# A change to a kernel

A Trainium2 kernel in raw Bass. Each change is traced through the code before it is run; then its result is given, and at the end why.

## The inputs

From the reference program:

~~~python
D_MODEL = 1024
BATCH = 1
SEQ = 512
DEPTH = 1
NSA_HEADS = 8
NSA_KV_GROUPS = 2
NSA_HEAD_DIM = 64
CMP_LEN = 32
CMP_STRIDE = 16
CMP_HIDDEN = 128
SLC_LEN = 64
N_SELECT = 16
WINDOW = 512
Q_BLOCK = 128
FORCE_SCORE = 1e4
HGRN_HEADS = 4
HGRN_KEY_DIM = 128
HGRN_VAL_DIM = 128
HGRN_CHUNK = 64
D_FF = -(-8 * D_MODEL // (3 * 256)) * 256
RMS_EPS = 1e-6
NSA_WIDTH = NSA_HEADS * NSA_HEAD_DIM
NSA_KV_WIDTH = NSA_KV_GROUPS * NSA_HEAD_DIM
HGRN_KEY_WIDTH = HGRN_HEADS * HGRN_KEY_DIM
HGRN_VAL_WIDTH = HGRN_HEADS * HGRN_VAL_DIM
MIX_WIDTH = NSA_WIDTH + HGRN_VAL_WIDTH
IN_SIZES = (NSA_WIDTH,) + (NSA_KV_WIDTH,) * 6 + (3 * NSA_HEADS, HGRN_KEY_WIDTH, HGRN_KEY_WIDTH, HGRN_VAL_WIDTH, HGRN_VAL_WIDTH)
IN_WIDTH = sum(IN_SIZES)
DEPTH_2 = 2
HEAD_DIM = 64
ROPE_THETA = 10000.0
BLOCK = 128
NORM_EPS = 1e-6
NEG_INF = -1e30
DA_HEADS = D_MODEL // (2 * HEAD_DIM)
DA_QK = DA_HEADS * 2 * HEAD_DIM
DA_V = DA_HEADS * 2 * HEAD_DIM
WINDOW_2 = 128
SW_HEADS = D_MODEL // HEAD_DIM
def setup_inputs(seed=0):
    out = dict(first_inputs(seed))
    for name, value in second_inputs(seed + 1).items():
        if name != "x":
            out[name + "_2"] = value
    return out
def setup_inputs(seed=0):
    import zlib
    import numpy as np
    out = dict(_drawn_inputs(seed))
    spreads = {}
    factors = {'norm_mix': 2.956,
     'q_norm': 8.0,
     'k_norm': 8.0,
     'hgrn_o_norm': 5.601,
     'norm_ffn': 3.302,
     'attn_norm_2': 3.063,
     'ffn_norm_2': 3.749,
     'da_q_norm_2': 6.359,
     'da_k_norm_2': 6.313,
     'da_subln_2': 4.28,
     'kv_norm_2': 8.0,
     'k_norm_2': 8.0,
     'sw_q_norm_2': 8.0,
     'sw_sinks_2': 195.788}
    for name, (base, spread) in spreads.items():
        noise = np.random.default_rng([zlib.crc32(name.encode()), seed]).standard_normal(out[name].shape)
        drawn = base * np.exp(spread * noise) if base else spread * noise
        out[name] = jnp.asarray(drawn.astype(out[name].dtype))
    for name, factor in factors.items():
        out[name] = (out[name] * factor).astype(out[name].dtype)
    return out
~~~

## The kernel

This version passes the check below. Parts that the changes do not touch are left out, as marked.

~~~python
from contextlib import ExitStack
import numpy as np
import concourse.bass as bass
from concourse import mybir
F = mybir.dt.float32
R = mybir.dt.float32r
BF = mybir.dt.bfloat16
I32 = mybir.dt.int32
U8 = mybir.dt.uint8
ALU = mybir.AluOpType
ACT = mybir.ActivationFunctionType
AX = mybir.AxisListType
# ... lines 13 to 15 left out
CH = 1024
NR, NW = 5, 4
C_ID, C_BO, C_ON, C_MC, C_VA, C_INV, C_EPS, C_HPI, C_SG, C_RM = 0, 128, 256, 384, 512, 516, 517, 518, 519, 576
C_N = 576 + 512
G_MIX, G_FFN, G_AT0, G_AT1, G_F0, G_F1, G_KV = 0, 8, 16, 24, 32, 40, 48
G_Q, G_KS, G_KW, G_DQ, G_DK, G_SUB, G_SQ, G_SK, G_HO = 56, 57, 58, 59, 60, 61, 62, 63, 64
G_LB, G_PK, G_PV, G_KC, G_SINK, G_LAM = 65, 73, 105, 137, 201, 217
G_N = 480
# ... lines 24 to 28 left out
def stages():
    out, u = {}, 0
    def add(name, units, n, x, ready, banks, **more):
        nonlocal u
        out[name] = Stage(name, u, n, x, ready, banks, **more)
        u += units
    def ffn(f, x, y, ready):
        m0 = k0 = 0
        for part, n in enumerate(PARTS):
# ... lines 38 to 42 left out
    add("in", 8, 8, "a", "h0", (0, 1, 2))
    add("vg", 4, 4, "a", "h0", (4, 5, 6, 7), ncols=280, per=2)
    add("hv", 4, 4, "a", "h0", (0, 1, 2, 3), ncols=512, per=2)
    add("h3", 12, 12, "a", "h0", (0, 1))
    add("wo", 8, 8, "a", "h1", (0, 1, 2))
    ffn("f1", "b", "a", "h2")
# ... lines 49 to 60 stand in the diff
    def __init__(self, engines):
        self.free = {e: 0 for e in engines}
        self.queue = {e: {} for e in engines}
        self.end, self.order, self.taken, self.now, self.n = {}, [], {}, 0, 0
        self.unit = 0
    def known(self, step, end):
        self.end[step] = end
    def add(self, engine, step, ns, *after, kind=None, first=0, lands=0, take=None):
        after = [a for a in after if a]
        q = self.queue[engine].setdefault(kind or step[0], [])
        q.append((step, ns, after, first, lands, take, self.n))
        self.n += 1
    def ready(self, item):
        step, ns, after, first, lands, take, n = item
# ... lines 75 to 83 left out
    def pick(self, engine):
        best = None
        for q in self.queue[engine].values():
# ... lines 87 to 91 left out
            first = q[0][3]
            if first == "split":
                first = -1 if q[0][0][1] <= self.unit + 1 else 2
# ... lines 95 to 122 left out
    def run(self):
        self.weigh()
        ends, idle = list(self.end.values()), 0
        while any(q for e in self.queue.values() for q in e.values()):
# ... lines 127 to 141 left out
            step, ns, after, first, lands, take, n = item
# ... lines 143 to 155 left out
def plan(ST, n_units):
    o = Order(("PE", "ACT", "DVE", "POOL", "SP"))
    last = {}
    for name, st in ST.items():
        for m in range(st.n):
            if st.per:
                if m < 8 // st.per:
# ... lines 163 to 174 stand in the diff
        for c in range(2):
            o.add("ACT", ("hi", s, c), 520, ("ld", s), s >= NW and last[s - NW], kind="hi", first="split")
        for c in range(2):
            o.add("DVE", ("lo", s, c), 620, ("hi", s, c), kind="lo", first="split")
    def evacuated(name, m):
        if name in ("in",):
            return ("xcv", m) if m < 2 else ("qn", "in", m)
        if name in ("vg", "hv", "vs"):
            return ({"vg": "e_vgv", "hv": "e_hvv", "vs": "e_vsv"}[name], m)
        if name in ("dv0", "dv1"):
            return ("e_dvv", m + 4 * int(name[2]))
        if name == "h3":
            return ("e_hv1", m)
        if name in ("qk", "ks", "sq"):
            return ("qn", name, m)
        if name[0] == "f" and name[2] == "g":
            return ("e_guv", name[0:2], int(name[3]), m)
        return ("resv", name, m)
    def bank_before(name, m):
        st = ST[name]
        first = {"in": [None] * 3, "vg": [None] * 4, "hv": [evacuated("in", 6), evacuated("in", 7), evacuated("in", 5),
                                                            ("nr", "in", 7)],
                 "h3": [("e_hvv", 0), ("e_hvv", 1)], "wo": [("hrsa", "h", 3), ("hrsa", "h", 3), ("ex", "n", 63)],
# ... lines 198 to 209 stand in the diff
        if m >= n_b:
            return evacuated(name, m - n_b)
        f, part = name[0:2], int(name[3])
        before = f"{f}g{part}" if name[2] == "d" else f"{f}d{part - 1}"
        return evacuated(before, m + ST[before].n - n_b)
    def operand(name, k):
# ... lines 216 to 218 left out
        return {"h0": ("xhv", k), "h1": ("mixv", k), "h2": ("rscv", "wo", k), "h3": ("rscv", "f1d2", k),
                "h4": ("omlv", "do", k), "h5": ("rscv", "do", k), "h6": ("rscv", "f2d2", k), "h7": ("xqv", k),
                "h8": ("omlv", "so", k), "h9": ("rscv", "so", k)}[st.ready]
    def dense(name, take=None, early=False):
        st = ST[name]
        if st.per:
            for ul in range(8 // st.per):
                u = st.u0 + ul
                for t in range(4 * st.per):
                    k, i = ul * st.per + t // 4, t % 4
                    half = (t // 4 + 1) * st.ncols > (st.per * st.ncols // 2 + 1) // 2 * 2
                    o.add("PE", ("tri", name, u, t), 3 * (st.ncols + 32) * 10 // 24, ("lo", u, int(half)),
                          operand(name, k), k == 0 and bank_before(name, i), u > 0 and t == 4 * st.per - 1 and last[u - 1],
                          kind=("tri", u), first=0 if early else 4 + u, take=take if k == 0 and i == 3 else None)
# ... lines 233 to 268 left out
    def head_norm(a, h, after, old=None):
# ... lines 270 to 283 left out
    def lazy(j):
# ... lines 285 to 287 left out
        o.add("ACT", ("lz3a", j), 1250, ("lz2v", j), first=-1)
        o.add("ACT", ("lz5a", j), 450, ("lz4", j))
    def softmax(a, n, wide, after, first, ready, prior):
# ... lines 291 to 293 left out
        for i in range(n):
# ... lines 295 to 297 left out
            if a == "d":
                o.add("PE", ("sc", a, i), 5 * w // 3 + 350, *after(i), ("ex", a, i - 1) if i else first)
            elif i % 2 == 0:
                o.add("PE", ("sc", a, i), 5 * w // 3 + 350, *after(i), ("ex", a, i - 2) if i else first)
            o.add("DVE", ("mx", a, i), two * (100 + w), ("sc", a, i if a == "d" else i // 2 * 2))
            o.add("ACT", ("ex", a, i), two * (320 + w * 7 // 10), ("mx", a, i),
                  ("tn", a, i - ring) if i >= ring else ("c_tp", i) if a == "n" else None)
            o.add("DVE", ("wt", a, i), (500 + 2 * w if a == "d" else 300 + w), ("ex", a, i), ready(i))
# ... lines 306 to 308 left out
                used = ("vl", a, i // 2 * 2 - 3) if i >= 4 else None
            else:
                used = ("vl", *chain[g - 2]) if g >= 66 else ("vl", "n", 63)
# ... lines 312 to 320 stand in the diff
    for k in range(10):
        o.add("DVE", ("ropev", k), 1300, ("pos_in",), kind="rope", first=3)
    o.add("DVE", ("sinv",), 500, ("ropev", 9), kind="rope", first=3)
    o.add("ACT", ("sina",), 4500, ("sinv",))
    dense("in")
    for m in range(2):
        o.add("DVE", ("xcv", m), 620, of("in", m), ("lz3a", 0))
# ... lines 328 to 330 left out
    for i in range(4):
        o.add("DVE", ("e_vgv", i), 700, of("vg", i), ("lz5a", 0))
# ... lines 333 to 337 left out
    for kv in range(2):
# ... lines 339 to 343 left out
        o.add("ACT", ("c_gea", kv), 3600, ("c_hid", kv, 3), ("zerosg",), *((("c_k1", 1), ("c_k1a", 1), ("rs", "in", 7), ("lz5a", 0)) if kv else ()))
# ... lines 345 to 476 left out
    for q in range(16):
# ... lines 478 to 490 left out
        if q % 2:
            o.add("ACT", ("omca", "so", pair), 500, ("vl", "s", q), pair >= 2 and ("omlv", "so", pair - 2))
            o.add("ACT", ("omha", "so", pair), 520, ("omca", "so", pair), last[ST["vs"].u0 + 1])
            o.add("DVE", ("omlv", "so", pair), 620, ("omha", "so", pair))
    dense("so")
    residual("so", "h9", 5)
# ... lines 497 to 502 left out
    def wait_ge(self, sem, value):
        if value > self.had.get(id(sem), 0):
            self.e.wait_ge(sem, value)
            self.had[id(sem)] = value
# ... lines 507 to 511 left out
NAMES = (
    "a_chain v_chain g_chain wh wl unit tm_p "
    "st_sq st_acc lz_a lz_e2 lz_pe lz_rst lz_ln lz_c oph op ff_o ff_up ff_y ff_hi ff_act "
    "in_o vg_o hv_o h3_o h3_t h3_v wo_o dv_o qk_o do_o ks_o vs_o sq_o so_o "
    "nm_sq nm_st nm_nr nm_rs nm_cs nm_q sw0 sw1 ks0 ks1 rope_v rope_a kt gain ci zeros zp "
    "gt_v gt_a gt lam_v lam_a lam lb_v lb_a lb ns "
# ... lines 518 to 524 stand in the diff
    def sbt(name, cols, dt=F):
        return ctx.enter_context(nc.sbuf_tensor(name, [128, cols], dt))
    with ctx:
        XT = sbt("XT", 8 * T)
        hx_only = ExitStack()
        HH = hx_only.enter_context(nc.sbuf_tensor("HH", [128, 8 * T], R))
        HL = hx_only.enter_context(nc.sbuf_tensor("HL", [128, 8 * T], R))
# ... lines 532 to 535 left out
        RAW = raw_only.enter_context(nc.sbuf_tensor("RAW", [128, NR * CH], F))
        raw_only.close()
        WL = sbt("WL", NR * CH, R)
# ... lines 539 to 546 left out
        P1 = first_only.enter_context(nc.sbuf_tensor("P1", [128, 38 * T], F))
        first_only.close()
        PX = sbt("PX", 22 * T)
        GH = sbt("GH", 8 * T, R)
        GL = sbt("GL", 8 * T, R)
# ... lines 552 to 554 left out
        GP = sbt("GP", G_N)
# ... lines 556 to 558 left out
        bank = [ctx.enter_context(nc.psum_tensor(f"bank{i}", [128, 512], F))[:, :] for i in range(8)]
        S = {name: ctx.enter_context(nc.semaphore("s_" + name)) for name in NAMES}
# ... lines 561 to 569 left out
        raw = cut(RAW, NR, CH)
        whs = cut(WH, NW, CH)
        wls = cut(WL, NR, CH)
        hi = {"a": cut(HH, 8), "b": cut(GH, 8)}
        lo = {"a": cut(HL, 8), "b": cut(GL, 8)}
        xt = cut(XT, 8)
# ... lines 576 to 581 stand in the diff
        qtt = [p1(4 + p, T) for p in range(4)]
        VP, PTC = p1(10, 2 * T), p1(14, 2 * T)
        vp = VP.rearrange("p (i b c) -> p i b c", i=4, b=4)
        OM, HV = p1(16, 4 * T), p1(20, 4 * T)
# ... lines 586 to 592 left out
        ra, rk, ri = pb[0:3]
        e2 = [pb[3]] + [CF[:, C_RM:C_RM + T]] * 5
# ... lines 595 to 598 left out
        p_n, p_d, p_s = pb[0:4], pb[0:4] + [hx[7], hx[15]], pb[0:4]
        pts_n, pts = pb[4:6] + tmp[4:6], pb[4:6]
        kw = PX[:, 0:5 * T].rearrange("p (k t) -> p k t", k=4)
        VW = PX[:, 10 * T:12 * T].rearrange("p (i k c) -> p i k c", i=4, k=4)
        pts_s = pb[4:6] + [PX[:, (12 + k) * T:(13 + k) * T] for k in range(2)]
# ... lines 604 to 613 left out
        units = []
# ... lines 615 to 625 left out
        def halves(s):
            n = units[s].shape[1]
            half = (n // 2 + 1) // 2 * 2
            return (0, half), (half, n)
        OP = {f"h{v}": 8 * v for v in range(10)}
        FF = {"f1": 0, "f2": 68, "f3": 136}
        FA = {"f1": 0, "f2": 22, "f3": 44}
        NM = {"in": -2, "qk": 6, "ks": 22, "sq": 24}
# ... lines 634 to 637 left out
        OUT = {n: n + "_o" for n in ("in", "vg", "hv", "h3", "wo", "qk", "do", "ks", "vs", "sq", "so")}
        OUT |= {"dv0": "dv_o", "dv1": "dv_o"}
        LAST = {n: s.u0 + s.n for n, s in ST.items()}
        NEXT = {"wo": "h2", "f1d2": "h3", "do": "h5", "f2d2": "h6", "so": "h9"}
# ... lines 642 to 644 left out
        FREE = {"h1": LAST["h3"], "h2": 0, "h3": LAST["f1g2"], "h4": LAST["f1d2"], "h5": LAST["qk"],
                "h6": LAST["f2g2"], "h7": LAST["f2d2"], "h8": ST["vs"].u0 + 2, "h9": LAST["sq"],
                "f1": (LAST["wo"], LAST["f1d0"], LAST["f1d1"]), "f2": (LAST["do"], LAST["f2d0"], LAST["f2d1"]),
                "f3": (LAST["so"], LAST["f3d0"], LAST["f3d1"])}
        PRE = {("hv", 0): ("in_o", 7), ("hv", 1): ("in_o", 8), ("hv", 2): ("in_o", 6), ("vg", 0): None,
               ("h3", 0): ("hv_o", 1), ("h3", 1): ("hv_o", 2), ("wo", 2): ("ex", 64),
               ("f1g0", 0): ("wo_o", 7), ("f1g0", 1): ("wo_o", 8), ("f1g0", 2): ("ex", 64), ("f1g0", 3): ("ex", 64),
# ... lines 652 to 662 stand in the diff
                AR[("wi", *at) if name == "wi" else ("hst", at[1]) if name == "hst" else (name, *at)] = n % 2
                n += 1
        def out_of(st):
# ... lines 666 to 670 left out
        def stacked(g):
            return f"ks{g % 2}", 64
        def rotated(st, m):
            if st == "ks":
                return tmp[m % 2]
            return qw[m % 4] if st == "sq" else (kd if m % 2 else qd)[m // 2 % 4]
        block = ctx.enter_context(nc.Block())
        @block.sync
        def _(e):
            p = Engine(e, None)
            def load(s):
                if s >= n_units:
# ... lines 683 to 689 stand in the diff
                    e.dma_start(W2, D["cmp_w2"]).then_inc(S["w2"], 16)
            def swap(st, m):
                g = NM[st] + m - 6
# ... lines 693 to 695 left out
                for a in range(0, 128, 32):
                    b = a + 32 if a % 64 == 0 else a - 32
                    e.dma_start(tmp[4 + m % 2][a:a + 32, :],
                                tmp[2 + m % 2][b:b + 32, :]).then_inc(S[f"sw{m % 2}"], 16)
# ... lines 700 to 706 left out
                        e.dma_start(kw[64 * half:64 * half + 64, 2 * m + c, 128:640],
                                    rotated(st, m)[64 * c:64 * c + 64, :]).then_inc(sem, 16)
            def load_x(m):
# ... lines 710 to 726 stand in the diff
                    steps[name](*at)
            for m in range(8):
                p.wait_ge(S["ff_o"], FF["f3"] + 60 + m + 1)
                e.dma_start(out[:, m, :], xt[m]).then_inc(S["outs"], 16)
            p.wait_ge(S["outs"], 8 * 16)
# ... lines 732 to 737 stand in the diff
                    p.wait_ge(S[nb_free[0][0]], nb_free[0][1])
                nb_free[0] = (sem, value)
            def ar_bank(sem, value):
# ... lines 741 to 744 left out
                return bank[k]
            def tri(name, u, t):
                st = ST[name]
                w_h, w_l = whs[u % NW], wls[u % NR]
                if st.per:
                    kk, i = t // 4, t % 4
                    p.wait_ge(S["wl"], 2 * u + 1 + int((kk + 1) * st.ncols > halves(u)[0][1]))
                    k = (u - st.u0) * st.per + kk
                    b = bank[st.banks[i]][:, 0:st.ncols]
# ... lines 754 to 757 left out
                    p.wait_ge(S["op"], OP[st.ready] + k + 1)
                    c, tok = kk * st.ncols, slice(i * 128, (i + 1) * 128)
                    x_h, x_l = hi[st.x][k][:, tok], lo[st.x][k][:, tok]
# ... lines 761 to 770 left out
                p.wait_ge(S["wl"], 2 * u + 1 + int((k + 1) * 128 > halves(u)[0][1]))
# ... lines 772 to 784 left out
                else:
                    p.wait_ge(S["op"], OP[st.ready] + k + 1)
# ... lines 787 to 792 left out
            def lazy_sum(j):
                p.wait_ge(S["cf"], 16)
                p.wait_ge(S["st_acc"], 8 * (j + 1))
                norm_bank("lz_e2", j + 1)
                e.matmul(nb, ones, ACC[:, :], start=True, stop=True).then_inc(S["lz_a"], 1)
            def lazy_column(j):
# ... lines 799 to 803 left out
            def qst(st, m):
# ... lines 805 to 807 left out
                e.matmul(nb, bones, sqb[1], start=True, stop=True).then_inc(S["nm_st"], 1)
            def c_hid(kv, q):
                p.wait_ge(S["c_xb"], 8 * (kv + 1))
                p.wait_ge(S["w1k" if kv == 0 else "w1v"], 16)
# ... lines 812 to 820 left out
            def c_k1(g):
                p.wait_ge(S["c_ge"], 4)
                p.wait_ge(S["w2"], 16)
# ... lines 824 to 829 left out
            def c_k2(g):
# ... lines 831 to 835 left out
                e.transpose(bank[7][:, 0:32], KCT[0:32, :], ident[0:32, 0:32]).then_inc(S["c_ktp"], 1)
# ... lines 837 to 867 left out
            def score_bank(s):
                if s % 64 >= 3:
                    p.wait_ge(S["ex"], s - 2)
                elif s < 64:
                    first = (("c_m", 8), ("c_m", 8), ("hv_o", 3))[s]
                    p.wait_ge(S[first[0]], first[1])
                elif s < 128:
                    p.wait_ge(S["dv_o"], {4: 1, 5: 2, 2: 7}[(4, 5, 2)[s % 3]])
                else:
                    p.wait_ge(S["vs_o"], 2)
                    p.wait_ge(S["ex"], 128)
                return scb[s % 3]
            def scores(s, q, k, mask, mcol, n):
                two = score_bank(s), score_bank(s + 1)
                p.wait_ge(S["cb"], 16)
# ... lines 883 to 888 left out
            def sc(a, n):
# ... lines 890 to 900 left out
                else:
# ... lines 902 to 905 left out
                    p.wait_ge(S["cb"], 16)
# ... lines 907 to 1008 left out
            def wi(h, i):
# ... lines 1010 to 1019 left out
                done.then_inc(S["hg_wi"], 1)
# ... lines 1021 to 1027 left out
            def ov(h, n):
                at, s = hx[4 * (h % 2) + 3], hx[12 + (3 * h + n - 1) % 2]
                p.wait_ge(S["hg_wc"], 3 * h + n)
# ... lines 1031 to 1034 left out
                done.then_inc(S["hg_ov"], 1)
            def hst(a, h):
# ... lines 1037 to 1043 left out
                e.matmul(b, ones, sqb[0], start=True, stop=True).then_inc(S["hn_st"], 1)
            steps = {"tri": tri, "lz1": lazy_sum, "lz4": lazy_column, "qst": qst, "c_hid": c_hid, "c_k1": c_k1, "c_k2": c_k2,
                     "c_v": c_v, "c_sc": c_sc, "c_tp": c_tp, "sc": sc, "tn": tn, "vl": vl, "base": base, "lmm": lmm,
                     "wi": wi, "ob0": ob0, "ov": ov, "hst": hst}
            for name, *at in PLAN:
                if name in steps:
                    steps[name](*at)
        @block.scalar
        def _(e):
            p = Engine(e, S["a_chain"])
            def table(name):
# ... lines 1055 to 1069 stand in the diff
                g = {"h2": 8, "h3": 16, "h5": 24, "h6": 32, "h9": 40}[nxt] + m
                p.wait_ge(S[sem], base + ST[st].m0 + m + 1)
                p.wait_ge(S["st_acc"], g)
                if nxt in ("h2", "h5"):
                    p.wait_ge(S["hn"], 4 if nxt == "h2" else 12)
                e.activation(sqb[0], xt[m], ACT.Square).then_inc(S["st_sq"], 1)
            def lazy_row(j):
                s = tmp[2]
                p.wait_ge(S["lz_e2"], j + 1)
                p.then(e.activation(s, e2[j], ACT.Ln, scale=1.0 / EPS))
                p.settle()
                e.activation(RST[:, :], s, ACT.Exp, scale=-0.5).then_inc(S["lz_rst"], 1)
            def lazy_column(j):
                c = LBT[:, 24:28]
                p.wait_ge(S["lz_pe"], j + 1)
                e.activation(c, nb[:, 0:8:2], ACT.Ln, bias=eps, scale=1.0 / 1024).then_inc(S["lz_ln"], 1)
                p.wait_ge(S["lz_ln"], j + 1)
                e.activation(c, c, ACT.Exp, scale=-0.5).then_inc(S["lz_c"], 1)
            def sin():
                p.wait_ge(S["rope_v"], 1)
                e.activation(RSN[:, :], ra, ACT.Sin, scale=CF[:, C_SG:C_SG + 1]).then_inc(S["rope_a"], 1)
                p.then(e.activation(rk, ra, ACT.Abs))
                p.settle()
                e.activation(RC[:, :], rk, ACT.Sin, scale=-1.0, bias=CF[:, C_HPI:C_HPI + 1]).then_inc(S["rope_a"], 1)
                table("ln")
            def qsq(st, m):
# ... lines 1096 to 1100 left out
                e.activation(sqb[1], bank[b], ACT.Square).then_inc(S["nm_sq"], 1)
            def rs(st, m):
# ... lines 1103 to 1107 left out
                e.activation(r, r, ACT.Exp, scale=-0.5).then_inc(S["nm_rs"], 1)
            def kt(st, m):
                p.wait_ge(S["in_o"], m + 1)
                for k in range(4):
                    g_, half = k // 2, k % 2
                    e.activation(ktt[m - 2][g_][64 * half:64 * half + 64, :],
                                 tmp[2 + m % 2][64 * g_:64 * g_ + 64, :], ACT.Copy).then_inc(S["kt"], 1)
            def e_vg(i):
                g = GT[:, i * 24:(i + 1) * 24]
                p.wait_ge(S["gt_v"], i + 1)
                e.activation(g, g, ACT.Exp, scale=-1.0).then_inc(S["gt_a"], 1)
# ... lines 1119 to 1128 left out
            def c_k1(g):
# ... lines 1130 to 1135 left out
                p.then(e.activation(SM[0:32, o + 1:o + 2], SM[0:32, o:o + 1], ACT.Ln, bias=eps[0:32, :],
                                    scale=1.0 / 64))
                p.settle()
                e.activation(SM[0:32, o + 2:o + 3], SM[0:32, o + 1:o + 2], ACT.Exp, scale=-0.5).then_inc(S["c_krs"], 1)
            def c_k2(g):
                p.wait_ge(S["c_ktp"], g + 1)
                p.wait_ge(S["zeros"], 3)
                e.activation(KC[:, g * 32:g * 32 + 31], bank[7][:, 0:31], ACT.Copy).then_inc(S["c_kc"], 1)
            def c_v(g):
                p.wait_ge(S["c_vmm"], g + 1)
                for r in range(4):
                    c = (2 * g + r // 2) * 128 + 64 * (r % 2)
                    e.activation(VC[32 * r:32 * r + 32, c:c + 64], bank[6][32 * r:32 * r + 32, 0:64],
                                 ACT.Copy).then_inc(S["c_vc"], 1)
# ... lines 1150 to 1152 left out
            def c_tp(i):
                p.wait_ge(S["c_tp"], i + 1)
                e.activation(PTC.rearrange("p (g t) -> p g t", g=2)[:, :, i * 128:(i + 1) * 128],
                             bank[6][:, 0:256].rearrange("p (g t) -> p g t", g=2), ACT.Copy).then_inc(S["c_pt"], 1)
            def exps(s, dst, n):
                o = 96 + 8 * (s % 16)
                p.wait_ge(S["mx"], s + 1)
                e.activation(dst[:, 0:n], scb[s % 3][:, 0:n], ACT.Exp, bias=SM[:, o:o + 1],
                             accum_out=SM[:, o + 1:o + 2]).then_inc(S["ex"], 1)
            def ex(a, n):
# ... lines 1163 to 1174 left out
                else:
# ... lines 1176 to 1184 left out
                    done.then_inc(S["ex"], 1)
                    e.activation(SM[:, o + 8:o + 10], SM[:, o:o + 2], ACT.Exp,
                                 bias=GP[:, G_SINK + h:G_SINK + h + 1]).then_inc(S["sk"], 1)
            def tc(a, n):
# ... lines 1189 to 1200 left out
                e.activation(pt[:, 0:w], ptb[:, 0:w], ACT.Copy).then_inc(S["tc"], 1)
            def nom(k):
                p.wait_ge(S["vl"], 16 * (k + 1))
                e.activation(OM[:, k * T:(k + 1) * T], ob, ACT.Copy).then_inc(S["n_om"], 1)
            def omc(st, pair):
                p.wait_ge(S["vl"], SP_["s"] + 2 * (pair + 1))
                if pair >= 2:
                    p.wait_ge(S["op"], OP["h8"] + pair - 1)
                e.activation(om3[pair % 2], ob, ACT.Copy).then_inc(S["s_om"], 1)
            def operand_hi(v, x_, k, src):
                p.wait_ge(S["unit"], FREE[v])
                e.activation(hi[x_][k], src, ACT.Copy).then_inc(S["oph"], 1)
# ... lines 1213 to 1219 left out
            def mix(k):
                p.wait_ge(S["hg_mix"], 4)
# ... lines 1222 to 1229 left out
            def e_h(m):
                src = tmp[m % 4] if m >= 4 else h3[m]
                p.wait_ge(S["h3_o"], m + 1)
                e.activation(h3[m], src, ACT.Tanh, scale=0.5).then_inc(S["h3_t"], 1)
# ... lines 1234 to 1247 left out
            def eqe(h):
                bc, eq = hx[4 * (h % 2)], hx[11]
                p.wait_ge(S["hg_kd"], h + 1)
                p.wait_ge(S["hg_wi"], 3 * h)
# ... lines 1252 to 1254 left out
            def wi(h, i):
                w = 3 * h + i - 1
                b = bank[AR["wi", h, i]]
                p.wait_ge(S["hg_wi"], w + 1)
                p.wait_ge(S["hg_ov"], w - 1)
                e.activation(hx[12 + w % 2][:, 0:i * 128], b[:, 0:i * 128], ACT.Copy).then_inc(S["hg_wc"], 1)
            def hsq(a, h):
                g = HN[a] + h
                if a == "h":
                    src, dst = nb, h3[h + 4]
                    p.wait_ge(S["hg_ov"], 3 * (h + 1))
                else:
                    src, dst = ob, om2[h % 2]
                    p.wait_ge(S["vl"], SP_["d"] + 4 * (h + 1))
                    if h >= 2:
                        p.wait_ge(S["op"], OP["h4"] + h - 1)
                p.wait_ge(S["hn"], g)
                if a == "d":
                    p.wait_ge(S["st_acc"], 24)
                e.activation(sqb[0], src, ACT.Square).then_inc(S["hn_sq"], 1)
                e.activation(dst, src, ACT.Copy).then_inc(S["hn_cp"], 1)
            def hrs(a, h):
                g = HN[a] + h
                b = bank[AR["hst", h]] if a == "h" else nb
                p.wait_ge(S["hn_st"], g + 1)
                e.activation(sqb[0], b, ACT.Ln, bias=eps, scale=1.0 / 128).then_inc(S["hn_ln"], 1)
                p.wait_ge(S["hn_ln"], g + 1)
                e.activation(sqb[0], sqb[0], ACT.Exp, scale=-0.5).then_inc(S["hn_rs"], 1)
            def silu(f, kk):
                g = FA[f] + kk
                s, (part, k) = tmp[g % 4], part_of(kk)
                p.wait_ge(S["ff_o"], FF[f] + ST[f"{f}g{part}"].m0 + 2 * k + 1)
                e.activation(s, s, ACT.Silu).then_inc(S["ff_up"], 1)
            def ff_high(f, kk):
                g = FA[f] + kk
                s, (part, k) = tmp[g % 4], part_of(kk)
                p.wait_ge(S["ff_y"], g + 1)
# ... lines 1292 to 1298 stand in the diff
                     "lv0a": lv0, "deca": dec, "wh0a": wh0, "eqea": eqe, "wia": wi, "hsqa": hsq, "hrsa": hrs,
                     "e_gua": silu, "fhia": ff_high}
            for name, *at in PLAN:
                if name in steps:
                    steps[name](*at)
        @block.vector
        def _(e):
            p = Engine(e, S["v_chain"])
            def split_lo(s, c):
                a, b = halves(s)[c]
                p.wait_ge(S["wh"], 2 * s + c + 1)
                e.tensor_tensor(wls[s % NR][:, a:b], raw[s % NR][:, a:b], whs[s % NW][:, a:b].bitcast(F),
                                ALU.subtract).then_inc(S["wl"], 1)
            def scaled(m, g0, v, x_):
                g, h = GP[:, g0 + m:g0 + m + 1], hi[x_][m]
                p.wait_ge(S["gp"], 16)
                p.wait_ge(S["unit"], FREE.get(v, 0))
                p.then(e.tensor_scalar(h, xt[m], g, None, ALU.mult))
# ... lines 1317 to 1324 stand in the diff
                p.wait_ge(S["gp"], 16)
                for k, (c, f) in enumerate(((G_Q, 0.125), (G_DQ, 0.125), (G_SQ, 0.125), (G_SUB, 1.0 - LAMBDA_INIT),
                                            (G_HO, 0.5))):
                    e.tensor_scalar(LBT[:, 32 + k:33 + k], GP[:, c:c + 1], f, None, ALU.mult).then_inc(S["gain"], 1)
            def res(st, m):
                b = bank[ST[st].banks[(ST[st].m0 + m) % len(ST[st].banks)]]
                sem, base = out_of(st)
                p.wait_ge(S["unit"], unit_of(st, m))
                e.tensor_tensor(xt[m], b, xt[m], ALU.add).then_inc(S[sem], 1)
            def res_scaled(st, m):
# ... lines 1335 to 1339 left out
                scaled(m, g0, nxt, x_)
# ... lines 1341 to 1343 left out
            def rope(k):
# ... lines 1345 to 1353 left out
                if k == 0:
                    p.wait_ge(S["pos"], 16)
                    p.wait_ge(S["cf"], 16)
# ... lines 1357 to 1370 left out
            def xc_(m):
                p.wait_ge(S["unit"], unit_of("in", m))
                p.wait_ge(S["lz_rst"], 1)
                e.tensor_tensor(xc[m], bank[m], RST[:, :], ALU.mult).then_inc(S["in_o"], 1)
            def nr(st, m):
# ... lines 1376 to 1378 left out
                p.wait_ge(S["lz_e2"], {"in": 1, "qk": 3, "ks": 5, "sq": 5}[st])
                if st == "in":
                    p.wait_ge(S["st_acc"], 8)
# ... lines 1382 to 1389 left out
            def qn(st, m):
# ... lines 1391 to 1449 left out
            def c_xb(kv, g, par):
                src = xc[kv][64 * g:64 * g + 64, :].rearrange("p (n l) -> p l n", l=16)
# ... lines 1452 to 1465 left out
            def c_sm(i):
# ... lines 1467 to 1478 left out
                e.tensor_tensor(q3, q3, SM[:, o:o + 8].unsqueeze(2).to_broadcast([128, 8, 32]),
                                ALU.subtract).then_inc(S["c_x"], 1)
# ... lines 1481 to 1516 left out
            def wt(a, n):
                w = (n % 4 + 1) * 128
                if a == "n":
# ... lines 1520 to 1523 left out
                    p.wait_ge(S["ex"], n + 1)
# ... lines 1525 to 1528 left out
                elif a == "d":
# ... lines 1530 to 1532 left out
                    p.wait_ge(S["ex"], s + 2)
# ... lines 1534 to 1540 left out
                else:
                    s, o = SC["s"] + 2 * n, 96 + 32 * (n % 4)
                    p.wait_ge(S["ex"], s + 2)
# ... lines 1544 to 1553 left out
            def operand_lo(v, x_, k, src):
                p.wait_ge(S["oph"], {"h1": 0, "h4": 8, "h8": 16}[v] + k + 1)
                e.tensor_tensor(lo[x_][k], src, hi[x_][k].bitcast(F), ALU.subtract).then_inc(S["op"], 1)
# ... lines 1557 to 1563 left out
            def bounds():
# ... lines 1565 to 1568 left out
                e.tensor_tensor(LBT[:, 8:12], l1, LBT[:, 0:4], ALU.subtract).then_inc(S["lb_v"], 1)
# ... lines 1570 to 1592 left out
            def ns():
                e.tensor_scalar(NS, GP[:, G_SINK:G_SINK + 16], -1.0, None, ALU.mult).then_inc(S["ns"], 1)
# ... lines 1595 to 1606 left out
            def lv0(h):
# ... lines 1608 to 1613 left out
                p.wait_ge(S["hg_ov"], 3 * (h - 1))
# ... lines 1615 to 1624 left out
            def dec(h, lv):
# ... lines 1626 to 1630 left out
                e.tensor_tensor(v[:, :, 0:m], edge, b3[:, :, 0:m], ALU.subtract).then_inc(S["hg_sv"], 1)
# ... lines 1632 to 1636 left out
            def lmm(h, lv):
# ... lines 1638 to 1642 left out
                e.copy_predicated(at, CI[:, lv * 128:(lv + 1) * 128].unsqueeze(1).to_broadcast([128, 4, 128]),
                                  bank[AR["lmm", h, lv]].rearrange("p (i t) -> p i t", i=4)).then_inc(S["hg_at"], 1)
            def wh0(h):
# ... lines 1646 to 1651 left out
                p.wait_ge(S["hg_ov"], 3 * (h - 1))
                e.tensor_tensor(kh.rearrange("p (n c) -> p n c", c=128), b4[:, :, 127:128].to_broadcast([128, 4, 128]),
                                b4, ALU.subtract).then_inc(S["hg_kd"], 1)
# ... lines 1655 to 1658 left out
            def wh1(h):
# ... lines 1660 to 1662 left out
                p.wait_ge(S["hg_ov"], 3 * (h - 1))
# ... lines 1664 to 1669 left out
            def hn(a, h):
# ... lines 1671 to 1674 left out
                e.scalar_tensor_tensor(dst, dst, gc, sqb[0], ALU.mult, ALU.mult).then_inc(S["hn"], 1)
                if a == "h":
                    p.wait_ge(S["hn"], g + 1)
                    p.wait_ge(S["h3_v"], h + 5)
                    e.tensor_tensor(dst, dst, h3[h + 8], ALU.mult).then_inc(S["hg_mix"], 1)
            def e_gu(f, part, m):
                st, k = ST[f"{f}g{part}"], m // 2
                g = FA[f] + ST[f"{f}d{part}"].k0 + k
                s, b = tmp[g % 4], bank[st.banks[(st.m0 + m) % 4]]
# ... lines 1684 to 1690 left out
                    e.tensor_tensor(s, b, s, ALU.mult).then_inc(S["ff_o"], 1)
            def ff_low(f, kk):
                g = FA[f] + kk
# ... lines 1694 to 1699 stand in the diff
                     "c_k1v": c_k1, "c_smv": c_sm, "c_swv": c_sw, "mx": mx, "wt": wt, "omlv": oml, "mixv": mix,
                     "boundsv": bounds, "bounds2": bounds_rest, "lamv": lam_, "lam2": lam_rest, "nsv": ns,
                     "e_hv1": e_h, "e_hv3": e_h_silu, "lv0v": lv0, "lv1v": lv1, "basev": base, "decv": dec,
                     "decw": dec_keys, "lmmv": lmm, "wh0v": wh0, "wh1v": wh_keys, "wh2v": wh1, "hn": hn,
                     "e_guv": e_gu, "flov": ff_low}
            for name, *at in PLAN:
                if name in steps:
                    steps[name](*at)
        @block.gpsimd
# ... lines 1709 to 1716 stand in the diff
                else:
                    p.wait_ge(S["st_acc"], g)
                    e.tensor_tensor(ACC[:, :], ACC[:, :], src, ALU.add).then_inc(S["st_acc"], 1)
            def consts():
                p.wait_ge(S["cii"], 16)
# ... lines 1722 to 1726 left out
            def cs(st, m):
                p.wait_ge(S[OUT[st]], m + 1)
                p.wait_ge(S["rope_a"], 2)
                e.tensor_tensor(tmp[m % 2], tmp[2 + m % 2], RC[:, :], ALU.mult).then_inc(S["nm_cs"], 1)
            def zero():
                p.wait_ge(S["vl"], SP_["s"])
                p.wait_ge(S["op"], OP["h4"] + 8)
                e.memset(kw[:, :, 0:128], 0.0).then_inc(S["zp"], 1)
            def dec(h, lv):
# ... lines 1736 to 1740 left out
                if m < 64:
                    e.tensor_tensor(v[:, :, m:2 * m], b3[:, :, m:2 * m], edge, ALU.subtract).then_inc(S["hg_sp"], 1)
# ... lines 1743 to 1760 left out
            steps = {"pag": accumulate, "zerosg": consts, "cs": cs, "zero": zero, "decg": dec, "dech": dec_queries,
# ... lines 1762 to 1765 left out
def constants():
    p = np.arange(128)
    cf = np.zeros((128, C_N), np.float32)
# ... lines 1769 to 1783 left out
    cb = np.zeros((128, 640), np.float32)
# ... lines 1785 to 1796 left out
def kernel(**inputs):
# ... lines 1798 to 1807 left out
    cf, cb, ci = constants()
# ... lines 1809 to 1828 left out
    qk = np.stack([qkv[:, 0:1024].reshape(1024, 8, 128), qkv[:, 1024:2048].reshape(1024, 8, 128)], 2)
# ... lines 1830 to 1865 left out
~~~

## The check

Each version is built for the chip and then run in the instruction-level simulator with its race detector on. The run must end, and the outputs must be finite and agree with the reference within bounds. A version can fail by a data race, a semaphore race, a deadlock, NaN or inf, wrong values, a read of memory that it has not written, or a refusal by the build. The simulator fills memory that was never written with NaN and refuses most reads of bytes that still belong to an earlier tile.

## Change 1, to the kernel above

~~~diff
--- before.py
+++ after.py
@@ -49,12 +49,12 @@
     add("dv0", 4, 4, "b", "h3", (4, 5, 6, 7), ncols=512, per=2)
     add("dv1", 4, 4, "b", "h3", (0, 1, 2, 3), ncols=512, per=2, m0=4)
     add("qk", 16, 16, "b", "h3", (0, 1))
-    add("do", 8, 8, "a", "h4", (0, 1))
+    add("do", 8, 8, "a", "h4", (0, 1, 4, 5))
     ffn("f2", "b", "a", "h5")
     add("ks", 2, 2, "b", "h6", (0, 1))
     add("vs", 2, 4, "b", "h6", (4, 5, 6, 7), ncols=256, per=4)
     add("sq", 8, 8, "a", "h7", (0, 1))
-    add("so", 8, 8, "b", "h8", (0, 1))
+    add("so", 8, 8, "b", "h8", (0, 1, 4, 5))
     ffn("f3", "a", "b", "h9")
     return out, u
 class Order:
@@ -163,12 +163,12 @@
                     last[st.u0 + m] = ("tri", name, st.u0 + m, 4 * st.per - 1)
             else:
                 last[st.u0 + m] = ("tri", name, st.u0 + m, st.kt - 1)
-    for m in range(8):
-        o.known(("x_in", m), 6500 + 1500 * m if m < 2 else 11500 + 1100 * m)
-    for s in range(NR):
-        o.known(("ld", s), 10500 + 1500 * s if s < 2 else 20000 + 2000 * s)
-    o.known(("cf_in",), 22000)
-    o.known(("pos_in",), 25000)
+    for m, t in enumerate((5600, 7000, 8900, 9600, 11500, 12200, 12900, 13600)):
+        o.known(("x_in", m), t)
+    for s, t in enumerate((6400, 8300, 10900, 17000, 18500)):
+        o.known(("ld", s), t)
+    o.known(("cf_in",), 15500)
+    o.known(("pos_in",), 21000)
     for s in range(n_units):
         if s >= NR:
             o.add("SP", ("ld", s), 380, last[s - NR], lands=3300)
@@ -198,12 +198,12 @@
                  "f1g0": [("resv", "wo", 6), ("resv", "wo", 7), ("ex", "n", 63), ("ex", "n", 63)],
                  "dv0": [("resv", "f1d2", 6), ("resv", "f1d2", 7), ("tc", "n", 63), ("nom", 3)],
                  "dv1": [("resv", "f1d2", 4), ("resv", "f1d2", 5), ("resv", "wo", 5), None],
-                 "qk": [("e_dvv", 4), ("e_dvv", 5)], "do": [("qn", "qk", 14), ("qn", "qk", 15)],
-                 "f2g0": [("resv", "do", 6), ("resv", "do", 7), ("ex", "d", 31), ("ex", "d", 31)],
+                 "qk": [("e_dvv", 4), ("e_dvv", 5)], "do": [("qn", "qk", 14), ("qn", "qk", 15), ("ex", "d", 31), ("ex", "d", 31)],
+                 "f2g0": [("resv", "do", m) for m in (4, 5, 6, 7)],
                  "ks": [("resv", "f2d2", 4), ("resv", "f2d2", 5)],
                  "vs": [("resv", "f2d2", 6), ("resv", "f2d2", 7), ("tc", "d", 31), ("hsqa", "d", 7)],
-                 "sq": [("qn", "ks", 0), ("qn", "ks", 1)], "so": [("qn", "sq", 6), ("qn", "sq", 7)],
-                 "f3g0": [("resv", "so", 6), ("resv", "so", 7), ("ex", "s", 31), ("ex", "s", 31)]}
+                 "sq": [("qn", "ks", 0), ("qn", "ks", 1)], "so": [("qn", "sq", 6), ("qn", "sq", 7), ("ex", "s", 31), ("ex", "s", 31)],
+                 "f3g0": [("resv", "so", m) for m in (4, 5, 6, 7)]}
         n_b = len(st.banks)
         if m < n_b and name in first:
             return first[name][m]
@@ -312,9 +312,10 @@
             o.add("ACT", ("tc", a, i), 100 + w, ("tn", a, i), used)
             yield i, w
     for m in range(8):
-        o.add("DVE", ("xhv", m), 1200, ("x_in", m))
-        o.add("ACT", ("xsa", m), 520, ("x_in", m), m >= 4 and ("pag", m - 4))
-        o.add("POOL", ("pag", m), 1300, ("xsa", m))
+        o.add("ACT", ("xha", m), 560, ("x_in", m), first=-1)
+        o.add("DVE", ("xhv", m), 700, ("xha", m), first=-1)
+        o.add("ACT", ("xsa", m), 560, ("xha", min(m + 3, 7)))
+        o.add("POOL", ("pag", m), 1300, ("xsa", m), ("xhv", 3))
     o.add("DVE", ("gainsv",), 500, ("x_in", 7))
     o.add("POOL", ("zerosg",), 3000, ("pos_in",), ("pag", 7))
     lazy(0)
@@ -518,7 +519,7 @@
     "c_xb c_hid c_ge c_kmm c_krs c_kn c_ktp c_kc c_vmm c_vc c_sc c_m c_x c_e c_w c_tp c_pt "
     "sc mx ex sk nm tp tc vl n_om s_om hn_sq hn_cp hn_st hn_ln hn_rs hn "
     "hg_k hg_ln hg_b hg_sv hg_sp hg_ex hg_mv hg_mp hg_mm hg_bm hg_at hg_kd hg_ke hg_qe hg_eb hg_kh hg_eq hg_ks "
-    "hg_wi hg_wc hg_ov hg_mix raw0 raw1 raw2 raw3 raw4 gp x0 x1 x2 x3 x4 x5 x6 x7 cf cb pos cii w1k w1v w2 outs"
+    "hg_wi hg_wc hg_ov hg_mix xh warm first raw0 raw1 raw2 raw3 raw4 gp x0 x1 x2 x3 x4 x5 x6 x7 cf cb pos cii w1k w1v w2 outs"
 ).split()
 def program(nc, D, out):
     ctx = ExitStack()
@@ -576,6 +577,7 @@
         tmp = cut(TMP, 6)
         pb = cut(PB, 6)
         sqb = cut(SQB, 2)
+        squares = tmp + pb[4:6]
         def p1(a, n):
             return P1[:, a * T:a * T + n]
         ktt = [[p1(2 * b + g, T) for g in range(2)] for b in range(2)]
@@ -652,11 +654,13 @@
                ("dv0", 0): ("ff_o", 67), ("dv0", 1): ("ff_o", 68), ("dv0", 2): ("tc", 64), ("dv0", 3): ("n_om", 4),
                ("dv1", 0): ("ff_o", 65), ("dv1", 1): ("ff_o", 66), ("dv1", 2): ("wo_o", 6),
                ("qk", 0): ("dv_o", 5), ("qk", 1): ("dv_o", 6), ("do", 0): ("qk_o", 15), ("do", 1): ("qk_o", 16),
-               ("f2g0", 0): ("do_o", 7), ("f2g0", 1): ("do_o", 8), ("f2g0", 2): ("ex", 128), ("f2g0", 3): ("ex", 128),
+               ("do", 2): ("ex", 128), ("do", 3): ("ex", 128), ("f2g0", 0): ("do_o", 5), ("f2g0", 1): ("do_o", 6),
+               ("f2g0", 2): ("do_o", 7), ("f2g0", 3): ("do_o", 8),
                ("ks", 0): ("ff_o", 68 + 65), ("ks", 1): ("ff_o", 68 + 66), ("vs", 0): ("ff_o", 68 + 67),
                ("vs", 1): ("ff_o", 68 + 68), ("vs", 2): ("tc", 96), ("vs", 3): ("hn_cp", 12),
                ("sq", 0): ("ks_o", 1), ("sq", 1): ("ks_o", 2), ("so", 0): ("sq_o", 7), ("so", 1): ("sq_o", 8),
-               ("f3g0", 0): ("so_o", 7), ("f3g0", 1): ("so_o", 8), ("f3g0", 2): ("ex", 160), ("f3g0", 3): ("ex", 160)}
+               ("so", 2): ("ex", 160), ("so", 3): ("ex", 160), ("f3g0", 0): ("so_o", 5), ("f3g0", 1): ("so_o", 6),
+               ("f3g0", 2): ("so_o", 7), ("f3g0", 3): ("so_o", 8)}
         AR, n = {}, 0
         for name, *at in PLAN:
             if name in ("base", "lmm", "wi") or name == "hst" and at[0] == "h":
@@ -683,7 +687,12 @@
                     return
                 if s >= NR:
                     p.wait_ge(S["unit"], s - NR + 1)
-                e.dma_start(raw[s % NR][:, 0:units[s].shape[1]], units[s]).then_inc(S[f"raw{s % NR}"], 16)
+                if s == 0:
+                    (a, b), (c, d) = halves(s)
+                    e.dma_start(raw[s][:, a:b], units[s][:, a:b]).then_inc(S["first"], 16)
+                    e.dma_start(raw[s][:, c:d], units[s][:, c:d]).then_inc(S["raw0"], 16)
+                else:
+                    e.dma_start(raw[s % NR][:, 0:units[s].shape[1]], units[s]).then_inc(S[f"raw{s % NR}"], 16)
                 if s == 6:
                     e.dma_start(w1[0], D["cmp_w1"][0]).then_inc(S["w1k"], 16)
                     e.dma_start(w1[1], D["cmp_w1"][1]).then_inc(S["w1v"], 16)
@@ -710,17 +719,20 @@
                 e.dma_start(xt[m], D["xT"][:, m, :]).then_inc(S[f"x{m}"], 16)
             e.dma_start(GP[:, :], D["gp"]).then_inc(S["gp"], 16)
             load_x(0)
+            load(0)
             load_x(1)
-            load(0)
             load(1)
-            for m in range(2, 8):
+            load_x(2)
+            load_x(3)
+            load(2)
+            for m in range(4, 8):
                 load_x(m)
             e.dma_start(CF[:, :], D["c_f"]).then_inc(S["cf"], 16)
+            load(3)
+            load(4)
             e.dma_start(CB[:, :], D["c_b"]).then_inc(S["cb"], 16)
             e.dma_start(ri.bitcast(I32), D["pos"].partition_broadcast(128)).then_inc(S["pos"], 16)
             e.dma_start(p1(8, 1024), D["c_i"]).then_inc(S["cii"], 16)
-            for s in range(2, NR):
-                load(s)
             steps = {"ld": load, "swp": swap, "stk": stack}
             for name, *at in PLAN:
                 if name in steps:
@@ -732,6 +744,9 @@
         @block.tensor
         def _(e):
             p = Engine(e, None)
+            p.wait_ge(S["warm"], 1)
+            for _ in range(6):
+                e.matmul(bank[7][:, 0:256], sqb[0][:, 0:128], sqb[0][:, 256:512], start=True, stop=True)
             nb_free, ar_free, ar_n = [None], [("h3_o", 11), ("h3_o", 12)], [0]
             def norm_bank(sem, value):
                 if nb_free[0]:
@@ -1055,15 +1070,20 @@
                 e.preload_act_table_set("exp_and_others" if name == "exp" else "natural_log_exp_and_others")
             def split_hi(s, c):
                 a, b = halves(s)[c]
-                p.wait_ge(S[f"raw{s % NR}"], 16 * (s // NR + 1))
+                if s == c == 0:
+                    p.wait_ge(S["first"], 16)
+                else:
+                    p.wait_ge(S[f"raw{s % NR}"], 16 * (s // NR + 1))
                 if s >= NW:
                     p.wait_ge(S["unit"], s - NW + 1)
                 e.activation(whs[s % NW][:, a:b], raw[s % NR][:, a:b], ACT.Copy).then_inc(S["wh"], 1)
+            def x_hi(m):
+                p.wait_ge(S[f"x{m}"], 16)
+                p.wait_ge(S["gp"], 16)
+                e.activation(hi["a"][m], xt[m], ACT.Copy, scale=GP[:, G_MIX + m:G_MIX + m + 1]).then_inc(S["xh"], 1)
             def x(m):
                 p.wait_ge(S[f"x{m}"], 16)
-                if m >= 4:
-                    p.wait_ge(S["st_acc"], m - 3)
-                e.activation(tmp[m % 4], xt[m], ACT.Square).then_inc(S["st_sq"], 1)
+                e.activation(squares[m], xt[m], ACT.Square).then_inc(S["st_sq"], 1)
             def res(st, m):
                 sem, base = out_of(st)
                 nxt = NEXT[st]
@@ -1292,7 +1312,7 @@
                 p.wait_ge(S["unit"], FREE[f][part])
                 e.activation(hi[ST[f + "d0"].x][k], s, ACT.Copy).then_inc(S["ff_hi"], 1)
             table("ln")
-            steps = {"table": table, "hi": split_hi, "xsa": x, "rsqa": res, "lz3a": lazy_row, "lz5a": lazy_column,
+            steps = {"table": table, "hi": split_hi, "xha": x_hi, "xsa": x, "rsqa": res, "lz3a": lazy_row, "lz5a": lazy_column,
                      "sina": sin, "qsq": qsq, "rs": rs, "kt": kt, "e_vga": e_vg, "c_gea": c_ge,
                      "c_k1a": c_k1, "c_k2a": c_k2, "c_va": c_v, "c_sma": c_sm, "c_tpa": c_tp, "ex": ex, "tc": tc,
                      "nom": nom, "omca": omc, "omha": omh, "mixa": mix, "boundsa": bounds, "lama": lam_, "e_ha": e_h,
@@ -1317,8 +1337,11 @@
                 p.settle()
                 e.scalar_tensor_tensor(lo[x_][m], xt[m], g, h.bitcast(F), ALU.mult, ALU.subtract).then_inc(S["op"], 1)
             def x(m):
+                p.wait_ge(S["xh"], m + 1)
                 p.wait_ge(S[f"x{m}"], 16)
-                scaled(m, G_MIX, "h0", "a")
+                p.wait_ge(S["gp"], 16)
+                e.scalar_tensor_tensor(lo["a"][m], xt[m], GP[:, G_MIX + m:G_MIX + m + 1], hi["a"][m].bitcast(F), ALU.mult,
+                                       ALU.subtract).then_inc(S["op"], 1)
             def xq(m):
                 scaled(m, G_AT1, "h7", "a")
             def consts():
@@ -1694,6 +1717,7 @@
                 x_, k = ST[f + "d0"].x, part_of(kk)[1]
                 p.wait_ge(S["ff_hi"], g + 1)
                 e.tensor_tensor(lo[x_][k], tmp[g % 4], hi[x_][k].bitcast(F), ALU.subtract).then_inc(S["ff_act"], 1)
+            e.memset(sqb[0], 1.0).then_inc(S["warm"], 1)
             steps = {"lo": split_lo, "xhv": x, "xqv": xq, "gainsv": consts, "resv": res, "rscv": res_scaled,
                      "lz2v": lazy, "ropev": rope, "sinv": sin, "xcv": xc_, "nr": nr, "qn": qn, "rot": rot,
                      "e_vgv": e_vg, "e_vgr": gates, "e_hvv": e_hv, "e_dvv": e_dv, "e_vsv": e_vs, "c_xbv": c_xb,
@@ -1709,8 +1733,10 @@
         def _(e):
             p = Engine(e, S["g_chain"])
             def accumulate(g):
-                src = tmp[g % 4] if g < 8 else sqb[0]
+                src = squares[g] if g < 8 else sqb[0]
                 p.wait_ge(S["st_sq"], g + 1)
+                if g == 0:
+                    p.wait_ge(S["op"], OP["h0"] + 4)
                 p.wait_ge(S["lz_pe"], g // 8)
                 if g % 8 == 0:
                     e.tensor_copy(ACC[:, :], src).then_inc(S["st_acc"], 1)
~~~

### Trace

1. Hunks in order.
- `add("do"…)` and `add("so"…)`: banks `(0, 1)` become `(0, 1, 4, 5)`.
- `plan`: new arrival estimates for `x_in`, `ld`, `cf_in` and `pos_in`.
- `bank_before`: entries for do, f2g0, so and f3g0.
- Planned steps: new ACT step `xha`; `xhv`, `xsa` and `pag` get new dependencies.
- NAMES: `xh`, `warm` and `first`.
- `squares = tmp + pb[4:6]`.
- `PRE`: waits for do, f2g0, so and f3g0.
- SP: load 0 is split over `first` and `raw0`; the prologue DMAs are reordered.
- PE: six matmuls into bank 7 from `sqb[0]`.
- ACT: `split_hi` waits on `first`; new `x_hi`; `x` writes `squares[m]` with no `st_acc` wait; table entry `xha`.
- DVE: `x` computes only lo; a memset of `sqb[0]` precedes the plan.
- POOL: `accumulate` reads `squares[g]` and waits on `op` at g = 0.

2. Banks of do. `res` reads `bank[ST[st].banks[(ST[st].m0 + m) % len(...)]]`, so m = 0..7 goes to banks 0,1,4,5,0,1,4,5. Who held 4 and 5 before? `score_bank` names the score banks as `(4, 5, 2)[s % 3]`, and the d scores are s = 64..127. `("do", 2): ("ex", 128)` waits for the 128th exp, so ACT has read every d score. The d max on DVE precedes its exp through `p.wait_ge(S["mx"], s + 1)`, so DVE's reads are covered too. Banks 0 and 1 keep qk_o 15 and 16.

3. Could ex 128 come after something that needs do m = 2? That unit's last step follows the whole of unit 0, whose k = 7 needs `omlv do 7`, which follows the last d head. The planned dependency `("ex", "d", 31)` names the same event, and the plan emits one dependency-respecting order, so no cycle arises.

4. f2g0 after do. Old PRE positions 2 and 3 waited on ex 128, the event that frees score banks 4 and 5, and `e_gu` indexes four banks; this fits (0,1,4,5). Bank 0 was last used by do m = 4, freed at do_o 5; bank 1 by m = 5, do_o 6; bank 4 by m = 6, do_o 7; bank 5 by m = 7, do_o 8. The new PRE gives exactly 5, 6, 7, 8, and `bank_before` gives m = 4..7. The wait inside `tri` for m ≥ 4 is left out; wo with three banks and h3 with two already pass through that path.

5. so and f3g0. The s scores are s = 128..159 on the same three banks, so ex 160 frees 4 and 5. so m = 4..7 ends on 0,1,4,5 and so_o 5..8 matches. Are 4 and 5 shared with `ob` or the transpose bank at that time? vs waits tc 96 for bank 6 and hn_cp 12 for bank 7, which places those users on 6 and 7. No overlap shows.

6. Split load. `halves(0)` for 1024 columns is (0,512),(512,1024). The first DMA increments `first` by 16, the second raw0 by 16. `split_hi(0,0)` waits first 16; `split_hi(0,1)` has s = 0, c = 1, so the chain `s == c == 0` is false and it waits raw0 16. Load 5 takes raw0 to 32 and `split_hi(5,0)` wants 16*(5//5+1) = 32. The counts agree. Each semaphore has one DMA in flight, as the Trainium skill's DMA page asks. WL lies over RAW, so lo is written in place: `split_lo(0,0)` writes columns 0..511 after wh 1, and the pending DMA touches only 512..1023. Load 5 issues after unit ≥ 1, later than all of these.

7. Prologue coverage. x 0,1,2,3 and 4..7, loads 0,1,2,3,4: each is issued once. No prologue load waits, as s < NR = 5, and the s == 6 branch is not entered. CF, CB, pos and cii keep their own semaphores, which consumers wait on (`cf`, `pos`, `cii`, `cb`); the order of issue carries no meaning.

8. `x_hi`. It waits x{m} and gp, then writes `hi["a"][m]`, float32r, from fp32 with a [128,1] scale. The skill's ScalarE page allows a per-partition pointer scale, and other ACT Copies already write hi tiles. gp arrives by the first DMA. Nothing uses HH earlier; the old FREE value for h0 was 0. Does the `xh` count name the right m? The xha steps sit in one FIFO by kind, so xh = m+1 means tile m.

9. DVE `x`. After xh m+1 it forms xt*g − hi into lo and increments op. op still counts 1..8 in order, and PE's `op >= k+1` covers hi through DVE's wait on xh. lo subtracts whatever hi holds, so a rounding difference between engines is compensated. The chain semaphore is counted by `Engine`, and dropping `p.then` drops its `settle` too.

10. Squares. T = 512 tiles: tmp[0..5], pb[4], pb[5] give eight distinct slots, so dropping `st_acc >= m-3` removes a reuse that no longer occurs. Who writes those slots next? `lazy_row(0)` writes tmp[2] after lz_e2, which follows PE's `st_acc >= 8`. `nr` for in waits st_acc 8. `swap` uses tmp[4], tmp[5] on values derived later. pb[4:6] and tmp[4:6] are `pts_n`, written by the n attention's `tc`, far later and after the norm. Might `rope` scribble on tmp[4] or pb[4]? Its body is partly left out; its named buffers are `ra, rk, ri = pb[0:3]`, and e2[0] is pb[3]. No printed line shows a clash.

11. POOL g = 0 waits op 4. DVE's four xhv need xha 0..3; on ACT, xsa 0 comes after xha 3 by `("xha", min(m + 3, 7))`. xha waits only on DMAs, so no cycle. Accumulate g waits st_sq g+1, and st_sq increments in m order; ACC follows as before.

12. Warm-up. `e.memset(sqb[0], 1.0)` fills 512 columns; PE waits warm 1, then reads 0..127 and 256..511. Operands are fp32 by the look of `hn`, which uses `sqb[0]` without a bitcast, and `ones` against `sqb[0]` is already a matmul. The output is 256 fp32 columns, inside one bank. Could a later writer of `sqb[0]` or reader of bank 7 overtake? The rewrites in `rsqa` and `hsq` come after later PE results, and the skill says matmuls complete in program order. Bank 7's next user is vg by PE with its own group start, so the leftover value is overwritten.

13. New plan timings reorder steps, but waits name counts within FIFO kinds or, like `unit`, counts that planned dependencies keep in order, and AR is derived from the plan itself. Three more semaphores leave the total plausibly below 256, the core's count, of which some are reserved.

14. Weighing: the riskiest access is do's use of banks 4 and 5, closed by `("do", 2): ("ex", 128), ("do", 3): ("ex", 128)` together with the do_o 5..8 waits. The remaining doubt is rope's unseen scratch and the unseen bank wait in `tri`. The forecast is that the check will be passed.

Verdict before the run: it passes the check (chance of passing: 84 in 100).

### Result

The version passed the check.

## Why change 1 passed

A near version failed with a semaphore race:

~~~text
SemaphoreRace: Activation (I-10840) waits for semaphore $220 s_raw0 >= 16, which can be met by SP (I-54) (incremented it to 16) and also by SP (I-55) (incremented it to 32): on hardware the wait may pass after either.
~~~

From that version to this one:

~~~diff
--- before.py
+++ after.py
@@ -315,6 +315,6 @@
         o.add("ACT", ("xha", m), 560, ("x_in", m), first=-1)
         o.add("DVE", ("xhv", m), 700, ("xha", m), first=-1)
-        o.add("ACT", ("xsa", m), 560, ("xha", 7))
-        o.add("POOL", ("pag", m), 1100, ("xsa", m), ("xhv", 7))
+        o.add("ACT", ("xsa", m), 560, ("xha", min(m + 3, 7)))
+        o.add("POOL", ("pag", m), 1300, ("xsa", m), ("xhv", 3))
     o.add("DVE", ("gainsv",), 500, ("x_in", 7))
     o.add("POOL", ("zerosg",), 3000, ("pos_in",), ("pag", 7))
@@ -520,5 +520,5 @@
     "sc mx ex sk nm tp tc vl n_om s_om hn_sq hn_cp hn_st hn_ln hn_rs hn "
     "hg_k hg_ln hg_b hg_sv hg_sp hg_ex hg_mv hg_mp hg_mm hg_bm hg_at hg_kd hg_ke hg_qe hg_eb hg_kh hg_eq hg_ks "
-    "hg_wi hg_wc hg_ov hg_mix xh warm raw0 raw1 raw2 raw3 raw4 gp x0 x1 x2 x3 x4 x5 x6 x7 cf cb pos cii w1k w1v w2 outs"
+    "hg_wi hg_wc hg_ov hg_mix xh warm first raw0 raw1 raw2 raw3 raw4 gp x0 x1 x2 x3 x4 x5 x6 x7 cf cb pos cii w1k w1v w2 outs"
 ).split()
 def program(nc, D, out):
@@ -688,6 +688,10 @@
                 if s >= NR:
                     p.wait_ge(S["unit"], s - NR + 1)
-                for a, b in halves(s) if s == 0 else ((0, units[s].shape[1]),):
-                    e.dma_start(raw[s % NR][:, a:b], units[s][:, a:b]).then_inc(S[f"raw{s % NR}"], 16)
+                if s == 0:
+                    (a, b), (c, d) = halves(s)
+                    e.dma_start(raw[s][:, a:b], units[s][:, a:b]).then_inc(S["first"], 16)
+                    e.dma_start(raw[s][:, c:d], units[s][:, c:d]).then_inc(S["raw0"], 16)
+                else:
+                    e.dma_start(raw[s % NR][:, 0:units[s].shape[1]], units[s]).then_inc(S[f"raw{s % NR}"], 16)
                 if s == 6:
                     e.dma_start(w1[0], D["cmp_w1"][0]).then_inc(S["w1k"], 16)
@@ -1067,6 +1071,8 @@
             def split_hi(s, c):
                 a, b = halves(s)[c]
-                parts = s // NR + 1 + (int(s > 0) if s % NR == 0 else 0) + (c if s == 0 else 0)
-                p.wait_ge(S[f"raw{s % NR}"], 16 * parts)
+                if s == c == 0:
+                    p.wait_ge(S["first"], 16)
+                else:
+                    p.wait_ge(S[f"raw{s % NR}"], 16 * (s // NR + 1))
                 if s >= NW:
                     p.wait_ge(S["unit"], s - NW + 1)
@@ -1731,5 +1737,5 @@
                 p.wait_ge(S["st_sq"], g + 1)
                 if g == 0:
-                    p.wait_ge(S["op"], OP["h0"] + 8)
+                    p.wait_ge(S["op"], OP["h0"] + 4)
                 p.wait_ge(S["lz_pe"], g // 8)
                 if g % 8 == 0:
~~~

The likeliest break is the split load of unit 0. It has two DMAs in flight at once, and ACT must know that the first half has landed before `split_hi(0, 0)` reads it.

The passing code gives each half its own semaphore. The first increments `S["first"]`, the second `S["raw0"]`. `if s == c == 0:` picks `first`; the second half waits for `raw0` at 16. Load 5 issues only after `p.wait_ge(S["unit"], s - NR + 1)`, by which time unit 0 is consumed and `raw0` stands at 16; its own wait is 32.

The near version sent both halves to `raw0`. Its `parts` gave 1, 2 and, for s = 5, 3, so waits of 16, 32 and 48: the totals were right. The message names the first of these, `s_raw0 >= 16`, met by I-54 and also by I-55. The deciding rule comes from the message and from the Trainium skill's DMA page: two DMAs in flight on one semaphore can fill each other's count, because each is split over engines that finish independently. On a chip the first half could be read stale; not run there.

The new uses of banks 4 and 5 are held by `("do", 2): ("ex", 128)`, `("so", 2): ("ex", 160)` and the matching waits.

The trace in hindsight. Step 3's "follows the whole of unit 0" rests on lines of `dense` that are left out. Step 6 decided it: it matched `first` 16, `raw0` 16 and load 5's 32 to their increments, and noted that each semaphore has one DMA in flight. The pass settles, for the simulator, the doubts about `rope`'s unseen scratch in step 10 and the unseen bank wait in `tri` in step 4. Steps 12 and 13 rested partly on guesses: fp32 operands "by the look of `hn`", and a semaphore total "plausibly below 256"; the build accepted both.

To carry over. When one DMA is split in two so that a consumer can start on the first half, check that each half in flight has its own semaphore; a correct running total on a shared one does not say which half landed.
